# A change to a kernel

A Trainium2 kernel in raw Bass. Each change is traced through the code before it is run; then its result is given, and at the end why.

## The inputs

From the reference program:

~~~python
D_MODEL = 1024
BATCH = 1
SEQ = 256
DEPTH = 2
MEM_LEN = 256
EPS = 1e-6
N_EVEN = (DEPTH + 1) // 2
N_ODD = DEPTH // 2
MLSTM_HEADS = 4
MLSTM_DQK = 64
MLSTM_DV = 128
MLSTM_CHUNK = 64
GATE_SOFTCAP = 15.0
SB_HEADS = 4
SB_DH = 128
SB_BLOCK = 128
GDN_HEADS = 8
GDN_DK = 128
GDN_DV = 128
GDN_CONV = 4
GDN_CHUNK = 64
XA_HEADS = 4
XA_DH = D_MODEL // XA_HEADS
D_FF = 4 * D_MODEL
ML_QK = MLSTM_HEADS * MLSTM_DQK
ML_V = MLSTM_HEADS * MLSTM_DV
SB_W = SB_HEADS * SB_DH
AB_SIZES = (ML_QK, ML_QK, ML_V, ML_V, MLSTM_HEADS, MLSTM_HEADS, SB_W, SB_W, SB_W)
AB_IN = sum(AB_SIZES)
AB_OUT = ML_V + SB_W
GDN_QK = GDN_HEADS * GDN_DK
GDN_VW = GDN_HEADS * GDN_DV
GDN_CONV_CH = 2 * GDN_QK + GDN_VW
C_SIZES = (GDN_CONV_CH, GDN_VW, GDN_HEADS, GDN_HEADS)
C_IN = sum(C_SIZES)
N_MIXERS = 2
N_POOL_LAYERS = (DEPTH + 1) // 2
N_ATTN_LAYERS = DEPTH // 2
POOL_WINDOWS = (2, 4, 8, 16)
N_POOL_GROUPS = len(POOL_WINDOWS)
POOL_GC = D_MODEL // N_POOL_GROUPS
HEAD_DIM = 64
N_KV_HEADS = 4
def setup_inputs(seed=0):
    out = dict(first_inputs(seed))
    for name, value in second_inputs(seed + 1).items():
        if name != "x":
            out[name + "_2"] = value
    return out
def setup_inputs(seed=0):
    import zlib
    import numpy as np
    out = dict(_drawn_inputs(seed))
    spreads = {}
    factors = {'ab_b_i': 8.0,
     'ab_head_gain': 5.332,
     'c_head_gain': 7.505,
     'xa_norm': 8.0,
     'mem_norm': 8.0,
     'pool_b_2': 2.81,
     'attn_b_qkv_2': 4.14,
     'ffn_conv_b_2': 3.289}
    for name, (base, spread) in spreads.items():
        noise = np.random.default_rng([zlib.crc32(name.encode()), seed]).standard_normal(out[name].shape)
        drawn = base * np.exp(spread * noise) if base else spread * noise
        out[name] = jnp.asarray(drawn.astype(out[name].dtype))
    for name, factor in factors.items():
        out[name] = (out[name] * factor).astype(out[name].dtype)
    return out
~~~

## The kernel

This version passes the check below. Parts that the changes do not touch are left out, as marked.

~~~python
import math
import numpy as np
import concourse.bass as bass
from concourse import mybir
from contextlib import ExitStack
F32 = mybir.dt.float32
F32R = mybir.dt.float32r
ACT = mybir.ActivationFunctionType
ALU = mybir.AluOpType
AX = mybir.AxisListType
ds = bass.ds
P = 128
T = 256
TT = T // P
D = 1024
KT = D // P
RING = 4
NEG = -1e30
EPS = 1e-6
LEVELS = 7
WINDOWS = (2, 4, 8, 16)
SWA_HEADS = 16
FF = 4096
# ... lines 24 to 29 stand in the diff
def shape_constants():
    i, j = np.arange(P)[:, None], np.arange(P)[None, :]
    parts = {}
    parts["ident"] = i == j
    parts["ones"] = np.ones((P, P))
    parts["suffix"] = i >= j
    parts["causal_min"] = np.concatenate([np.where(i <= j, 0, NEG), np.zeros((P, P))], 1)
    parts["causal_add"] = np.where(i <= j, 0, NEG)
    parts["strict"] = i < j
    parts["strict_min"] = np.where(i < j, 0, NEG)
    for b in range(LEVELS):
        parts[f"level{b}"] = ((i >> (b + 1)) == (j >> (b + 1))) & (((i >> b) & 1) == 0) & (((j >> b) & 1) == 1)
    for h in range(8):
        parts[f"select{h}"] = np.repeat(i == h, P, 1)
    parts["unit_col"] = np.repeat(np.arange(79)[None, :] == 39, P, 0)
    s, t = np.arange(T)[:, None], np.arange(T)[None, :]
    for w in WINDOWS:
# ... lines 47 to 54 stand in the diff
        arrays.append(v.astype(np.float32))
        n += v.shape[1]
    return np.ascontiguousarray(np.concatenate(arrays, 1)), at
CONST, CONST_AT = shape_constants()
VECTORS = [
    [("mem_norm", 0, 8), ("mix_norm", 0, 16), ("xa_norm", 0, 16), ("mlp_norm", 0, 16), ("norm_mix_2", 0, 16),
# ... lines 61 to 67 left out
STREAM = [("memkv", 32), ("ab_in", 24), ("ab_o", 8), ("xq0", 8), ("xo0", 8), ("mlp0", 64),
          ("gdn_in", 32), ("gdn_o", 8), ("xq1", 8), ("xo1", 8), ("mlp1", 64),
          ("pool", 2), ("ffn0", 66), ("qkv", 12), ("swa_o", 8), ("ffn1", 66)]
UNIT0, UNITS = {}, 0
for _name, _n in STREAM:
    UNIT0[_name] = UNITS
    UNITS += _n
TURNS = ["mem", "ab", "ab_o", "xq0", "xo0", "mlp0", "gdn", "gdn_o", "xq1", "xo1", "mlp1", "pool", "ffn0", "swa",
# ... lines 76 to 82 stand in the diff
EVACS = [("memkv", 8), ("ab_in", 6), ("xq0", 2), ("gdn_in", 8), ("xq1", 2), ("qkv", 3)]
EVAC0, _n = {}, 0
for _name, _k in EVACS:
    EVAC0[_name] = _n
    _n += _k
def root_at(name):
    n = 0
    for k, (who, signals, _, _) in enumerate(ROOTS):
        n += signals
        if who == name:
            return n, k
    raise KeyError(name)
class Order:
    def __init__(self, eng, sem):
        self.eng, self.sem, self.count, self.turn = eng, sem, 0, 0
    def __call__(self, ins):
        ins.then_inc(self.sem, 1)
        self.count += 1
        self.eng.wait_ge(self.sem, self.turn + self.count)
    def loop(self, i, per):
        self.turn, self.start, self.per = i * per, self.count, per
    def end(self, turns):
        assert self.count - self.start == self.per, (self.count - self.start, self.per)
        self.turn, self.count = 0, self.start + turns * self.per
def program(nc, a, out):
    ctx = ExitStack()
    with ctx:
# ... lines 110 to 113 left out
        def at(name, shape, word, dt=F32):
            n = int(np.prod(shape))
            assert word + n <= SLAB, (name, word + n)
            return nc.alloc_sbuf_tensor_at(name, [P] + list(shape), dt, offset=first + 4 * word)
# ... lines 118 to 121 left out
        PS = ctx.enter_context(nc.psum_tensor("PS", [P, 8, 512], F32))
        x = sb("x", [TT, D])
        xn_at = place[0]
        xn = sb("xn", [TT, D])
        xt_at = place[0]
# ... lines 127 to 135 left out
        ss = sb("ss", [16])
        var = sb("var", [16])
        rstd = sb("rstd", [16])
        inv_ms = sb("inv_ms", [2])
        neghalf = sb("neghalf", [16])
        eps_col = sb("eps_col", [1])
        gbias = sb("gbias", [8])
        ffn_gain = sb("ffn_gain", [2, KT])
        sinks = sb("sinks", [SWA_HEADS])
        vbias = sb("vbias", [256])
        K1 = sb("K1", [KT, T])
        V1 = sb("V1", [TT, D])
        arena_at = place[0]
        shared_at = SLAB - 4096
        K0 = at("K0", [KT, T], shared_at)
        V0 = at("V0", [TT, D], shared_at + 2048)
# ... lines 152 to 157 stand in the diff
                self.tag, self.word, self.end = tag, start, end
            def __call__(self, name, *shape):
                t = at(f"{self.tag}_{name}", list(shape), self.word)
                self.word += (int(np.prod(shape)) + 7) // 8 * 8
                assert self.word <= self.end, (name, self.word - self.end)
                return t
        A = Arena("start")
        vec_rows = A("vec_rows", len(VECTORS), P)
        A = Arena("ab")
        ab_qk = A("qk", 4, T)
        ab_v = A("v", TT, 4, 132)
        ab_og = A("og", TT, 512)
        sb_q, sb_k = A("sq", 4, T), A("sk", 4, T)
        sb_v = A("sv", TT, 512)
# ... lines 172 to 183 left out
        A = Arena("xa")
# ... lines 185 to 188 left out
        A = Arena("mlp", end=shared_at - 4096)
        relu = A("relu", 2, 4, T)
        relu2 = A("relu2", 2, 4, T)
        A = Arena("glu", end=shared_at - 4096)
# ... lines 193 to 196 left out
        A = Arena("gd", end=SLAB)
# ... lines 198 to 207 left out
        A = Arena("gdc", start=over, end=SLAB)
        gd_pad = A("pad", 2, 4, 264)
        gd_acc = A("acc", 2, 4, T)
        gd_sq = [at("gd_sqq", [8, T], over - 2048), at("gd_sqk", [8, T], over - 4096)]
        gd_rows = at("gd_rows", [8, T], xn_at)
        gd_Y = at("gd_Y", [2, 8, P], xt_at)
        gd_S = at("gd_S", [8, P], xt_at + 2048)
        gd_vn = at("gd_vn", [8, P], xt_at + 3072)
        gd_o = xn
        gd_osqt = at("gd_osqt", [2, D], over + 2048)
        A = Arena("gds", start=arena_at + 19472, end=SLAB)
        gd_cols = A("cols", 7, 8)
        gd_eg, gd_beg, gd_kdc, gd_gl = A("eg", 8), A("beg", 8), A("kdc", 8), A("gl", 8)
        gd_nea, gd_last = A("nea", 8), A("last", 8)
        A = Arena("swa")
# ... lines 223 to 229 stand in the diff
        sw_qb = A("qb", 8)
        def C(name):
            n, w = CONST_AT[name]
            return const[:, n:n + w]
# ... lines 234 to 241 left out
        def vec(name, k, i=0):
            b, n = vec_at(name, k)
            return cols[:, b, ds(n + i, 1)] if not isinstance(i, int) else cols[:, b, n + i:n + i + 1]
        ident, ones = C("ident"), C("ones")
# ... lines 246 to 248 left out
        def sem(name):
            return ctx.enter_context(nc.semaphore(name))
        raw_landed = [sem(f"raw_landed{s}") for s in range(RING)]
        hi_done, lo_done, w_used = sem("hi_done"), sem("lo_done"), sem("w_used")
        const_landed, vec_landed, x_landed = sem("const_landed"), sem("vec_landed"), sem("x_landed")
        mem_landed, misc_landed, bc_landed = sem("mem_landed"), sem("misc_landed"), sem("bc_landed")
# ... lines 255 to 261 stand in the diff
        glu_in, glu_conv, glu_silued, glu_mult = sem("glu_in"), sem("glu_conv"), sem("glu_silued"), sem("glu_mult")
        (ab_gates, ab_f, ab_lnf, ab_rows_done, ab_turned, ab_args, ab_decayed, ab_scores, ab_probs, ab_outs, ab_norm,
         ab_sq, ab_mixed) = [sem(f"ab_{n}_s") for n in (
             "gates", "f", "lnf", "rows", "turned", "args", "decayed", "scores", "probs", "outs", "norm", "sq", "mixed")]
        sb_z, sb_kept, sb_lned, sb_sped, sb_cum, sb_arg, sb_w, sb_out = [
            sem(f"sb_{n}_s") for n in ("z", "kept", "ln", "sp", "cum", "arg", "w", "out")]
        xa_scores, xa_max, xa_exp, xa_probs, xa_turned, xa_pt_act, xa_pt_dve = [
            sem(f"xa_{n}_s") for n in ("scores", "max", "exp", "probs", "turned", "pt_act", "pt_dve")]
        (gd_conv, gd_free, gd_gates_s, gd_f, gd_lnf, gd_rows_s, gd_sqd, gd_sums, gd_rooted, gd_logs, gd_colt,
         gd_colk, gd_exps, gd_bcast, gd_args, gd_decayed, gd_kk, gd_qk, gd_vt, gd_tok, gd_scaled, gd_made, gd_masked,
         gd_yps, gd_ysb, gd_xps, gd_xnew, gd_fin_pe, gd_fin_act, gd_fin_dve, gd_mixed, gd_osq_s) = [
             sem(f"gd_{n}_s") for n in (
# ... lines 274 to 281 stand in the diff
        def halves(v, size, which):
            return v.rearrange("p h (a w t) -> p h a w t", w=2, t=size)[:, :, :, which, :]
        block = ctx.enter_context(nc.Block())
# ... lines 285 to 288 left out
        def _(sp):
            def load(u, src, i=0, per=0, halves=False):
                slot, n, _ = slot_of(u, i, per)
                if u >= RING:
                    sp.wait_ge(lo_done, n - RING + 1)
                dst = w_raw[:, slot].rearrange("p k (h n) -> p (k h) n", h=2) if halves else w_raw[:, slot]
                sp.dma_start(dst, src).then_inc(raw_landed[slot], 16)
# ... lines 296 to 330 left out
            sp.dma_start(const[:, :], a["const"]).then_inc(const_landed, 16)
            sp.dma_start(xn[:, :, :], a["mem"][0].rearrange("(t p) n -> p t n", p=P)).then_inc(mem_landed, 16)
            for b, rows in enumerate(VECTORS):
                n = 0
                for who, r0, count in rows:
                    src = a[who]
                    if len(src.shape) == 3:
                        src = src.rearrange("a b c -> (a b c)")
                    elif len(src.shape) == 2:
                        src = src.rearrange("a b -> (a b)")
                    src = src.rearrange("(r c) -> r c", c=P)[r0:r0 + count, :]
                    sp.dma_start(vec_rows[n:n + count, b, :], src).then_inc(vec_landed, 16)
                    n += count
            load_chunk(0, a["xa_wk"][0], 0)
            sp.dma_start(x[:, :, :], a["x"][0].rearrange("(t p) n -> p t n", p=P)).then_inc(x_landed, 16)
            sp.wait_ge(gate_zeroed, 1)
            abg = a["ab_w_in"][0].rearrange("(k p) n -> p k n", p=P)
            cg = a["c_w_in"][0].rearrange("(k p) n -> p k n", p=P)
            with nc.allow_non_contiguous_dma("gate columns and per-partition values"):
                for dst, src in (
# ... lines 351 to 359 left out
                    sp.dma_start(dst, src).then_inc(misc_landed, 16)
# ... lines 361 to 368 left out
            def cross(l):
                load_square(UNIT0[f"xq{l}"], a["xa_wq"][l])
                load_square(UNIT0[f"xo{l}"], a["xa_wo"][l])
                if l == 1:
                    sp.wait_ge(x_updates, X_COUNT["xq1"])
                    for k, who in enumerate(("final_norm", "norm_f_2", "pool_b_2", "pool_scale_2")):
                        src = a[who]
                        if len(src.shape) == 3:
                            src = src.rearrange("a b c -> a (b c)")
                        elif len(src.shape) == 1:
                            src = src.rearrange("(a n) -> a n", a=1)
                        sp.dma_start(bc[:, k, :], src.broadcast_to([P, D])).then_inc(bc_landed, 16)
# ... lines 381 to 384 left out
            def pool():
                for k in range(2):
                    u = UNIT0["pool"] + k
                    sp.wait_ge(lo_done, u - RING + 1)
                    sp.dma_start(w_raw[:, u % RING].rearrange("p g (k n) -> p (g k) n", k=2),
                                 a["pool_w_2"][0, 2 * k:2 * k + 2].rearrange("g (k p) n -> p (g k) n", p=P))\
                        .then_inc(raw_landed[u % RING], 16)
            def swa():
                with sp.Fori(0, 3) as i:
# ... lines 394 to 399 left out
            cross(1)
            load_mlp(UNIT0["mlp1"], a["mlp_w1"][1], a["mlp_w2"][1])
            pool()
# ... lines 403 to 411 stand in the diff
            pool.memset(gate_w[:, :, :, :], 0.0).then_inc(gate_zeroed, 1)
            pool.memset(f32(zeros[:, :]), 0.0).then_inc(pool_set, 1)
# ... lines 414 to 425 stand in the diff
            root("ab")
            root("ab_heads")
            root("xq0")
            root("mlp0")
            pool.wait_ge(x_updates, X_COUNT["gdn"])
            pool.memset(gd_pad[:, 0, :, 0:3], 0.0).then_inc(pool_set, 1)
            pool.memset(gd_pad[:, 1, :, 0:3], 0.0).then_inc(gd_free, 2)
            root("gdn")
            pool.wait_ge(gd_tok, 2)
            pool.wait_ge(gd_exps, 1)
            def by_column(v, column):
                return pool.tensor_tensor(v, v, column.unsqueeze(2).broadcast_to([P, 8, P]), ALU.mult)
            by_column(gd_kd[:, :, :], gd_kdc[:, :]).then_inc(gd_scaled, 1)
            for c in range(2):
                by_column(gd_bv[:, c], gd_cols[:, 2 + c]).then_inc(gd_scaled, 1)
            root("gdn_heads0")
# ... lines 442 to 449 stand in the diff
            root("swa")
            pool.wait_ge(x_updates, X_COUNT["ffn1"])
            pool.memset(glu_pad[:, :, :, 0:2], 0.0).then_inc(pool_set, 1)
            root("ffn1")
            root("final2")
        @block.scalar
        def _(act):
            order = Order(act, act_order)
            nxt = [0]
            def split(u, i=0, per=0):
# ... lines 460 to 463 left out
                act.activation(w_hi[:, slot], w_raw[:, slot], ACT.Copy).then_inc(hi_done, 1)
# ... lines 465 to 471 left out
            def squares(src, dst=None):
                for t in range(TT):
                    act.activation(xn[:, t] if dst is None else dst[:, 4 * t:4 * t + 4].rearrange("p k t -> p (k t)"), src[:, t], ACT.Square,
                                   accum_out=ss[:, t:t + 1]).then_inc(sq_done, 1)
            def activations(turn, gain):
                n = TURNS.index(turn)
                for b in range(4):
                    act.wait_ge(turned, 4 * n + b + 1)
# ... lines 480 to 488 stand in the diff
                act.wait_ge(x_updates, X_COUNT[name])
                squares(x)
            def square_evac(u0, evac, n=2):
# ... lines 492 to 499 left out
            def to_features(dst):
                return lambda i: act.activation(dst[:, ds(4 * i, 4), :].rearrange("p (b k) t -> p b k t", b=2),
                                                PS[:, ds(2 * i, 2), :].rearrange("p b (k t) -> p b k t", k=2), ACT.Copy)
            def to_tokens(dst, func=ACT.Copy):
                return lambda i: act.activation(dst[:, :, ds(512 * i, 512)], PS[:, ds(2 * i, 2), :], func)
# ... lines 505 to 510 stand in the diff
                square_evac(8 * k, kind(dst))
            def ab():
                act.wait_ge(x_landed, 16)
                norm("ab", lambda k: vec("mix_norm", k))
# ... lines 515 to 517 left out
                act.activation(ab_qk[:, 0:2], PS[:, 0, :].rearrange("p (k t) -> p k t", k=2), ACT.Copy)
                act.activation(ab_qk[:, 2:4], PS[:, 1, :].rearrange("p (k t) -> p k t", k=2), ACT.Copy,
                               scale=64 ** -0.5).then_inc(evac_act, 1)
# ... lines 521 to 528 left out
                act.activation(ab_v[:, :, :, 0:128], PS[:, 2:4, :].rearrange("p t (h d) -> p t h d", h=4),
                               ACT.Copy).then_inc(evac_act, 1)
# ... lines 531 to 537 left out
                act.activation(decay[:, :, :], decay[:, :, :], ACT.Exp).then_inc(ab_decayed, 1)
                splits(3)
                chunk_done(u + 15)
                act.activation(sb_q[:, :, :].rearrange("p (b k) t -> p b k t", b=2),
                               PS[:, 2:4, :].rearrange("p b (k t) -> p b k t", k=2), ACT.Copy,
                               scale=128 ** -0.5).then_inc(evac_act, 1)
                splits(1)
                act.wait_ge(ab_norm, 1)
                act.activation(hsq[:, :, :], hmix[:, :, 0:512], ACT.Square).then_inc(ab_sq, 1)
                splits(3)
                chunk_done(u + 19)
                act.activation(sb_k[:, :, :].rearrange("p (b k) t -> p b k t", b=2),
                               PS[:, 0:2, :].rearrange("p b (k t) -> p b k t", k=2), ACT.Copy).then_inc(evac_act, 1)
# ... lines 551 to 557 left out
                act.activation(sb_v[:, :, :], PS[:, 2:4, :], ACT.Copy).then_inc(evac_act, 1)
                act.wait_ge(sb_arg, 1)
                act.activation(sb_ln[:, :, :], sb_zs[:, :, :], ACT.Exp).then_inc(sb_w, 1)
                splits(1)
                act.wait_ge(sb_out, 1)
                act.activation(hmix[:, :, 512:].rearrange("p t (h d) -> p h t d", h=4),
                               PS[:, 0:4, :].rearrange("p h (t d) -> p h t d", t=2)[:, :, :, 0:128],
                               ACT.Copy).then_inc(ab_mixed, 1)
                activations("ab_o", lambda k: vec("ab_head_gain", k) if k < 4 else one_col)
                splits(8)
            def cross(l):
                late_norm(f"xq{l}", lambda k: vec("xa_norm", 8 * l + k))
                square_evac(UNIT0[f"xq{l}"], to_features(xa_q))
                def copy_pt(h):
                    act.wait_ge(xa_turned, 4 * l + h + 1)
                    act.activation(xa_pt[:, h], PS[:, h, :].rearrange("p (m t) -> p m t", m=2),
                                   ACT.Copy).then_inc(xa_pt_act, 1)
                for h in range(4):
                    act.wait_ge(xa_max, 4 * l + h + 1)
                    for t in range(TT):
                        act.activation(xa_p[:, h, t], PS[:, 4 + h, t * T:t * T + T], ACT.Exp, scale=xa_rs[:, t:t + 1],
                                       bias=xa_nm[:, 2 * h + t:2 * h + t + 1],
                                       accum_out=xa_s[:, 2 * h + t:2 * h + t + 1]).then_inc(xa_exp, 1)
# ... lines 581 to 584 left out
            def mlp(l):
# ... lines 586 to 588 left out
                def hidden(c, q, u_last, i, per):
# ... lines 590 to 594 left out
                    act.activation(hid_hi[:, q], relu[:, q], ACT.Square).then_inc(hid_hi_done, 1)
# ... lines 596 to 611 left out
            def glu(l):
# ... lines 613 to 617 left out
                def hidden(c, q, u_last, i, per, fill):
                    chunk_done(u_last, i, per)
                    src = PS[:, 2 * q:2 * q + 2, :].rearrange("p b (k t) -> p b k t", k=2)
# ... lines 621 to 632 left out
                    act.activation(hid_hi[:, q, 0:2], glu_prod[:, q], ACT.Copy).then_inc(hid_hi_done, 1)
# ... lines 634 to 653 left out
            def gdn():
# ... lines 655 to 672 left out
                for b in range(2):
                    act.activation(gd_sq[b][:, :, :], gd_qkv[:, 8 * b:8 * b + 8], ACT.Square).then_inc(gd_sqd, 1)
# ... lines 675 to 680 left out
                act.activation(gd_kd[:, :, :].rearrange("p (b k) t -> p b k t", b=2),
                               PS[:, 0:2, :].rearrange("p b (k t) -> p b k t", k=4), ACT.Copy).then_inc(gd_tok, 1)
                act.activation(gd_bv[:, :, :, :].rearrange("p c (b k) t -> p (c b) k t", k=4),
                               PS[:, 2:6, :].rearrange("p b (k t) -> p b k t", k=4), ACT.Copy).then_inc(gd_tok, 1)
# ... lines 685 to 696 left out
                act.activation(gd_kdc[:, :], gd_gl[:, :], ACT.Exp).then_inc(gd_exps, 1)
                act.wait_ge(gd_args, 1)
                act.activation(gd_U[:, :, :, :], gd_U[:, :, :, :], ACT.Exp).then_inc(gd_decayed, 1)
                splits(2)
                act.wait_ge(gd_args, 2)
                act.activation(gd_E[:, :, :, :], gd_E[:, :, :, :], ACT.Exp).then_inc(gd_decayed, 1)
                splits(1)
                chunk_done(u0 + 31)
                act.activation(gd_gate[:, :, 512:D], PS[:, 2:4, :], ACT.Silu).then_inc(evac_act, 1)
                splits(1)
                with act.Fori(0, LEVELS - 1) as i:
                    for g in range(2):
                        act.wait_ge(gd_yps, 2 * i + (g + 1))
                        act.activation(gd_Y[:, g].rearrange("p (b k) t -> p b k t", b=2), group_banks(g, 0),
                                       ACT.Copy).then_inc(gd_ysb, 1)
                for n, (dst, bank) in enumerate(((gd_vn, 0), (gd_S, 4), (gd_vn, 0))):
                    act.wait_ge(gd_fin_pe, n + 1 if n < 2 else 4)
                    act.activation(dst[:, :, :].rearrange("p (b k) t -> p b k t", b=2),
                                   PS[:, bank:bank + 2, :].rearrange("p b (k t) -> p b k t", k=4),
                                   ACT.Copy).then_inc(gd_fin_act, 1)
                    if n == 1:
                        order(act.activation(gd_o[:, 0].rearrange("p (b n) -> p b n", b=2), PS[:, 2:4, :], ACT.Copy))
                        act.activation(gd_osqt[:, 0], gd_o[:, 0], ACT.Square).then_inc(gd_osq_s, 1)
                act.wait_ge(gd_fin_pe, 5)
                act.activation(gd_o[:, 1].rearrange("p (b n) -> p b n", b=2), PS[:, 4:6, :], ACT.Copy).then_inc(gd_fin_act, 1)
                act.wait_ge(gd_fin_dve, 2)
                act.activation(gd_osqt[:, 1], gd_o[:, 1], ACT.Square).then_inc(gd_osq_s, 1)
                activations("gdn_o", lambda k: vec("c_head_gain", 0))
# ... lines 725 to 732 stand in the diff
                u0 = UNIT0["qkv"]
                act.wait_ge(sw_den, 1)
                for c in range(2):
                    splits(3)
                    chunk_done(u0 + 4 * c + 3)
                    for f in range(4):
                        last = act.activation(sw_q[:, 4 * c + f], PS[:, 2 * (c % 2) + f // 2, (f % 2) * T:(f % 2) * T + T],
                                              ACT.Identity, scale=0.125, bias=sw_qb[:, 4 * c + f:4 * c + f + 1])
# ... lines 741 to 744 left out
                for g in range(4):
                    r = slice(64 * (g % 2), 64 * (g % 2) + 64)
                    b, n = vec_at("attn_b_qkv_2", 8 + g // 2)
                    for half in range(2):
                        last = act.activation(sw_k[64 * half:64 * half + 64, g], PS[r, 0, (g // 2) * T:(g // 2) * T + T],
# ... lines 750 to 766 stand in the diff
            cross(0)
            mlp(0)
            gdn()
# ... lines 770 to 775 left out
            act.wait_ge(x_updates, X_COUNT["final2"])
            squares(x)
        @block.vector
        def _(dve):
# ... lines 780 to 790 left out
            def activations(turn, gain):
                n = TURNS.index(turn)
                for k in range(KT):
                    dve.wait_ge(xt_hi, 8 * n + 2 * (k // 2) + 2)
                    dve.scalar_tensor_tensor(XTl[:, k], PS[:, 4 + k // 2, (k % 2) * T:(k % 2) * T + T], gain(k),
# ... lines 796 to 803 stand in the diff
            def late_norm(name, gain):
                activations(name, gain)
            def square_splits(u0, n=2):
# ... lines 807 to 810 left out
            def square_add(u0):
                with dve.Fori(0, 2) as i:
# ... lines 813 to 816 left out
                    dve.tensor_tensor(xs, PS[:, ds(2 * i, 2), :], xs, ALU.add).then_inc(x_updates, 1)
                    split(u0 + RING + 3, i, 4)
                nxt[0] += 8
            def wide_add(u_last, late=None):
                if late:
                    dve.wait_ge(rstd_done, root_at(late)[1] + 1)
                    dve.tensor_tensor(inv_ms[:, :], rstd[:, 0:2], rstd[:, 0:2], ALU.mult).then_inc(squared, 1)
                    dve.wait_ge(squared, 1 if late == "mlp0" else 2)
                splits(3)
                dve.wait_ge(w_used, u_last + 1)
                for t in range(TT):
                    xs = x[:, t].rearrange("p (b n) -> p b n", b=2)
                    y = PS[:, 4 + 2 * t:6 + 2 * t, :]
                    if late:
                        add = dve.scalar_tensor_tensor(xs, y, inv_ms[:, t:t + 1], xs, ALU.mult, ALU.add)
                    else:
                        add = dve.tensor_tensor(xs, y, xs, ALU.add)
                    add.then_inc(x_updates, 1)
# ... lines 835 to 847 left out
            def ab():
# ... lines 849 to 853 left out
                dve.tensor_scalar(ab_rows[0:4, 1], PS[32:36, 7, 0:T], gbias[32:36, 0:1], None, ALU.add).then_inc(ab_f, 1)
# ... lines 855 to 888 left out
                dve.tensor_reduce(ss[:, 0:8], hsq[:, :, :].rearrange("p t (h d) -> p (t h) d", h=4), AX.X,
                                  ALU.add).then_inc(sq_done, 1)
# ... lines 891 to 900 left out
                dve.wait_ge(rstd_done, root_at("ab_heads")[1] + 1)
# ... lines 902 to 911 left out
            def cross(l):
                late_norm(f"xq{l}", lambda k: vec("xa_norm", 8 * l + k))
                square_splits(UNIT0[f"xq{l}"])
                dve.wait_ge(rstd_done, root_at(f"xq{l}")[1] + 1)
                dve.tensor_scalar(xa_rs[:, 0:2], rstd[:, 0:2], 1 / 16, None, ALU.mult)
                order(dve.tensor_scalar(xa_rs[:, 2:4], rstd[:, 0:2], -1 / 16, None, ALU.mult))
                def maxima(h):
                    dve.wait_ge(xa_scores, 4 * l + h + 1)
                    m = slice(2 * h, 2 * h + 2)
                    order(dve.tensor_reduce(xa_m[:, m], PS[:, 4 + h, :].rearrange("p (t s) -> p t s", t=2), AX.X,
                                            ALU.max))
                    dve.tensor_tensor(xa_nm[:, m], xa_m[:, m], xa_rs[:, 2:4], ALU.mult).then_inc(xa_max, 1)
                def normalise(h):
                    dve.wait_ge(xa_exp, 8 * l + 2 * h + 2)
                    order(dve.reciprocal(xa_r[:, 2 * h:2 * h + 2], xa_s[:, 2 * h:2 * h + 2]))
                    for t in range(TT):
                        last = dve.tensor_scalar(xa_p[:, h, t], xa_p[:, h, t], xa_r[:, 2 * h + t:2 * h + t + 1], None, ALU.mult)
                    last.then_inc(xa_probs, 1)
# ... lines 930 to 1016 left out
            def gdn():
# ... lines 1018 to 1056 left out
                dve.scalar_tensor_tensor(R[0:8, 5], R[0:8, 2], 0.5, R[0:8, 6], ALU.mult, ALU.add).then_inc(gd_logs, 1)
# ... lines 1058 to 1098 left out
                    dve.tensor_tensor(gd_XT[:, g], wide_mask("ident"), gd_um[:, g], ALU.subtract)
                    dve.wait_ge(gd_xps, g + 1)
                    dve.tensor_tensor(four(gd_X[:, g]), C("ident").unsqueeze(1).unsqueeze(1).broadcast_to([P, 2, 4, P]),
                                      group_banks(g, 0), ALU.subtract).then_inc(gd_xnew, 1)
# ... lines 1103 to 1125 left out
                def mixed(c):
# ... lines 1127 to 1129 left out
                    dve.tensor_reduce(ss[:, 0:8], gd_osqt[:, c].rearrange("p (h d) -> p h d", h=8), AX.X,
                                      ALU.add).then_inc(sq_done, 1)
                    dve.wait_ge(rstd_done, root_at(f"gdn_heads{c}")[1] + 1)
                    dve.tensor_tensor(gd_o[:, c].rearrange("p (h d) -> p h d", h=8), gate.rearrange("p (h d) -> p h d", h=8),
                                      rstd[:, 0:8].unsqueeze(2).broadcast_to([P, 8, P]), ALU.mult).then_inc(gd_mixed, 1)
# ... lines 1135 to 1138 left out
                for h in range(8):
                    o = gd_o[:, 1, h * P:(h + 1) * P]
                    last = dve.scalar_tensor_tensor(o, PS[:, 6 + h // 4, (h % 4) * P:(h % 4) * P + P], gd_eg[:, h:h + 1], o,
                                                    ALU.mult, ALU.add)
                last.then_inc(gd_fin_dve, 1)
                dve.wait_ge(gd_fin_dve, 2)
                mixed(1)
                activations("gdn_o", lambda k: vec("c_head_gain", 0))
# ... lines 1147 to 1157 stand in the diff
                    s = slice(512 * c, 512 * c + 512)
                    dve.wait_ge(w_used, UNIT0["pool"] + c + 1)
                    order(dve.tensor_tensor(xn[:, :, s], PS[:, 2 * c:2 * c + 2, :],
                                            bc[:, 2, s].unsqueeze(1).broadcast_to([P, 2, 512]), ALU.add))
                    order(dve.tensor_tensor(xn[:, :, s], xn[:, :, s], bc[:, 3, s].unsqueeze(1).broadcast_to([P, 2, 512]),
                                            ALU.mult))
                    dve.tensor_tensor(x[:, :, s], x[:, :, s], xn[:, :, s], ALU.add).then_inc(x_updates, 1)
            def swa():
                norm("swa", lambda k: vec("norm_mix_2", 8 + k))
                b, n = vec_at("attn_b_qkv_2", 0)
                dve.tensor_scalar(sw_qb[:, :], cols[:, b, n:n + 8], 0.125, None, ALU.mult).then_inc(sw_den, 1)
                u0 = UNIT0["qkv"]
                splits(12)
# ... lines 1171 to 1201 stand in the diff
            cross(0)
            mlp(0)
            gdn()
            cross(1)
# ... lines 1206 to 1210 left out
            dve.wait_ge(rstd_done, root_at("final2")[1] + 1)
            for t in range(TT):
                dve.scalar_tensor_tensor(xn[:, t], x[:, t], rstd[:, t:t + 1], bc[:, 1], ALU.mult, ALU.mult)\
                    .then_inc(xn_ready, 1)
        @block.tensor
        def _(pe):
            mm = pe.matmul
            def kt_pair_wait(turn, j):
                pe.wait_ge(xt_lo, 8 * TURNS.index(turn) + 2 * j + 2)
# ... lines 1220 to 1233 left out
            def feature_unit(slot, j, bank, i, tiles=4):
                for k in range(2):
                    kt = 2 * j + k
                    for f in range(tiles):
                        if isinstance(i, int):
                            dst = PS[:, bank + 2 * i + f // 2, (f % 2) * T:(f % 2) * T + T]
                        else:
                            dst = PS[:, ds(bank + 2 * i + f // 2, 1), (f % 2) * T:(f % 2) * T + T].rearrange("p a n -> p (a n)")
# ... lines 1242 to 1245 left out
            def chunk(u, turn, unit, bank, bank_i=0, i=0, per=0):
                for j in range(4):
                    slot, n, _ = slot_of(u + j, i, per)
                    if turn:
                        kt_pair_wait(turn, j)
                    pe.wait_ge(lo_done, n + 1)
                    unit(slot, j, bank, bank_i).then_inc(w_used, 1)
            def square(u0, turn, unit):
                with pe.Fori(0, 2) as i:
                    chunk(u0, turn, unit, 0, i, i, 4)
            def turn(name, src=xn, wait=lambda b: None):
                for b in range(4):
                    wait(b)
                    for k in range(2):
                        for t in range(TT):
                            f = 2 * b + k
                            last = pe.transpose(PS[:, 4 + b, k * T + t * P:k * T + t * P + P],
                                                src[:, t, f:D:KT] if name in ("ffn0", "ffn1") else
                                                src[:, t, f * P:f * P + P], ident)
# ... lines 1265 to 1272 stand in the diff
                for k in range(KT):
                    mm(PS[0:width, 7, 0:T], gate_w[:, which, k, 0:width], f32(XTh[:, k]), start=k == 0, stop=False)
                    last = mm(PS[0:width, 7, 0:T], gate_w[:, which, k, 0:width], f32(XTl[:, k]), start=False, stop=k == KT - 1)
# ... lines 1276 to 1278 left out
            for b, rows in enumerate(VECTORS):
                n = sum(count for _, _, count in rows)
                last = pe.transpose(PS[:, b // 4, (b % 4) * P:(b % 4) * P + n], vec_rows[0:n, b, :], ident[0:n, 0:n])
            last.then_inc(vec_turned, 1)
            norm("mem")
# ... lines 1284 to 1349 left out
            def cross(l):
# ... lines 1351 to 1365 left out
                for h in range(4):
# ... lines 1367 to 1371 left out
                    last.then_inc(turned, 1)
                square(UNIT0[f"xo{l}"], f"xo{l}", token_unit)
            def wide(name, n, wu):
                u0, h0 = UNIT0[name], HID0[name]
                def second(u, c, q, i, per):
                    pe.wait_ge(hid_lo_done, c + (h0 + 1))
                    for j in range(wu):
                        slot, nn, _ = slot_of(u + j, i, per)
                        pe.wait_ge(lo_done, nn + 1)
                        half = j % 2
# ... lines 1382 to 1525 left out
            def pool():
                pe.wait_ge(xn_ready, 2 * NORMS.index("pool") + 2)
                for b in range(4):
# ... lines 1529 to 1534 left out
                    last.then_inc(turned, 1)
                pe.wait_ge(evac_act, EVAC0["xq1"] + 2)
                for c in range(2):
                    u = UNIT0["pool"] + c
                    pe.wait_ge(lo_done, u + 1)
                    for g in range(2):
                        grp = 2 * c + g
                        kt_pair_wait("pool", grp)
# ... lines 1543 to 1548 left out
            def swa():
# ... lines 1550 to 1554 left out
                for j in range(4):
# ... lines 1556 to 1558 left out
                    for k in range(2):
                        kt = 2 * j + k
                        for t in range(TT):
                            s = slice(t * P, t * P + P)
                            last = three(PS[:, 1, t * T:t * T + T], XTh[:, kt, s], XTl[:, kt, s], w_hi[:, slot, k, T:512],
                                         w_lo[:, slot, k, T:512], kt == 0 and t == 0, kt == KT - 1)
                    last.then_inc(w_used, 1)
# ... lines 1566 to 1572 stand in the diff
                        q, k = sw_q[r, h // 2], sw_k[r, grp]
                        mm(PS[:, 4 + j, 0:P], q[:, 0:P], k[:, 0:P], start=True, stop=True)
                        last = mm(PS[:, 4 + j, P:384], q[:, P:T], k[:, 0:T], start=True, stop=True)
                    last.then_inc(sw_scores, 1)
                scores(0)
                pe.wait_ge(v_kept, 1)
                for grp in range(4):
                    if grp + 1 < 4:
                        scores(grp + 1)
                    pe.wait_ge(sw_probs, grp + 1)
                    if grp:
# ... lines 1584 to 1590 stand in the diff
                    for h in range(4 * b, 4 * b + 4):
                        f, r = h // 2, slice(64 * (h % 2), 64 * (h % 2) + 64)
                        o = (f % 2) * T
                        v = [sw_v[:, s, 64 * (h // 4):64 * (h // 4) + 64] for s in range(2)]
# ... lines 1595 to 1597 left out
                    last.then_inc(turned, 1)
# ... lines 1599 to 1627 left out
~~~

## The check

Each version is built for the chip and then run in the instruction-level simulator with its race detector on. The run must end, and the outputs must be finite and agree with the reference within bounds. A version can fail by a data race, a semaphore race, a deadlock, NaN or inf, wrong values, a read of memory that it has not written, or a refusal by the build. The simulator fills memory that was never written with NaN and refuses most reads of bytes that still belong to an earlier tile. The race detector takes semaphore waits and drains, with what follows from them, as order. Queue order serves between TensorE's matmuls and transposes, except in the row-tile case below; on another engine it does not order a compute instruction's write after an earlier compute instruction's read, whatever the distance. It also counts as data races, when nothing orders them, two engines on one PSUM bank and 32-partition quadrant, reads included; two matmuls from different row tiles of one tiling mode into one bank and quadrant; and two Pool instructions in which different Q7 cores both read or both write the same 16 partitions, the cores being counted from each operand's start partition. A wait on an engine's compute instruction covers its earlier compute instructions. Most reads of SBUF or PSUM bytes last written under another tensor's name are refused, padding included.

## Change 1, to the kernel above

~~~diff
--- before.py
+++ after.py
@@ -24,6 +24,7 @@
 GLU = 2816
 HID0 = {"mlp0": 0, "mlp1": FF // 512, "ffn0": 2 * (FF // 512), "ffn1": 2 * (FF // 512) + GLU // 256}
 NORMS = ["mem", "ab", "gdn", "pool", "ffn0", "swa", "ffn1"]
+NORMS_ACT = [name for name in NORMS if name != "pool"]
 XN_LAST = 2 * len(NORMS) + 2
 POOL_SET = {"start": 3, "ab": 4, "gdn": 5, "ffn0": 6, "ffn1": 7}
 MISC = 16 * 11
@@ -47,8 +48,7 @@
         m = ((s <= t) & (s > t - w)) / np.minimum(t + 1, w) - (s == t)
         parts[f"pool{w}"] = np.concatenate([m[:P], m[P:, P:]], 1)
     dist = np.concatenate([i - j, i + P - j, i - j], 1)
-    parts["dist"] = dist
-    parts["band_add"] = np.where((dist >= 0) & (dist < P), 0, NEG)
+    parts["dist"] = np.where((dist >= 0) & (dist < P), dist, -NEG)
     at, arrays, n = {}, [], 0
     for name, v in parts.items():
         at[name] = (n, v.shape[1])
@@ -76,7 +76,7 @@
          "swa_o", "ffn1"]
 ROOTS = [("mem", 2, 2, 1 / D), ("ab", 2, 2, 1 / D), ("ab_heads", 1, 8, 1 / 128), ("xq0", 2, 2, 1 / D),
          ("mlp0", 2, 2, 1 / D), ("gdn", 2, 2, 1 / D), ("gdn_heads0", 1, 8, 1 / 128), ("gdn_heads1", 1, 8, 1 / 128), ("xq1", 2, 2, 1 / D),
-         ("mlp1", 2, 2, 1 / D), ("final1", 2, 2, 1 / D), ("pool", 2, 2, 1 / D), ("ffn0", 2, 2, 1 / D),
+         ("mlp1", 2, 2, 1 / D), ("final1", 4, 2, 1 / D), ("ffn0", 2, 2, 1 / D),
          ("swa", 2, 2, 1 / D), ("ffn1", 2, 2, 1 / D), ("final2", 2, 2, 1 / D)]
 X_COUNT = {"ab": 0, "xq0": 2, "mlp0": 4, "gdn": 6, "xq1": 8, "mlp1": 10, "final1": 12, "pool": 14, "ffn0": 16,
            "swa": 18, "ffn1": 20, "final2": 22}
@@ -152,6 +152,7 @@
         bc = at("bc", [4, D], shared_at)
         hid_hi = at("hid_hi", [2, 4, T], shared_at - 4096, F32R)
         hid_lo = at("hid_lo", [2, 4, T], shared_at - 2048, F32R)
+        sq_junk = at("sq_junk", [2 * KT, T], xt_at)
         K_of, V_of = [K0, K1], [V0, V1]
         class Arena:
             def __init__(self, tag, start=arena_at, end=shared_at):
@@ -223,7 +224,7 @@
         sw_q = A("q", KT, T)
         sw_k = A("k", 4, T)
         sw_v = A("v", TT, T)
-        sw_s = A("s", 4, 384)
+        sw_s = A("s", 2, 4, 384)
         sw_pt = A("pt", 16, 384)
         sw_m, sw_nm, sw_sum = A("m", 2, 16), A("nm", 2, 16), A("sum", 2, 16)
         sw_es, sw_r = A("es", 2, 16), A("r", 2, 16)
@@ -255,7 +256,8 @@
         out_landed, gate_zeroed, pool_set = sem("out_landed"), sem("gate_zeroed"), sem("pool_set")
         vec_turned, vec_kept = sem("vec_turned"), sem("vec_kept")
         x_updates, evac_act, v_kept = sem("x_updates"), sem("evac_act"), sem("v_kept")
-        sq_done, rstd_done, xn_ready, squared = sem("sq_done"), sem("rstd_done"), sem("xn_ready"), sem("squared")
+        sq_done, rstd_done, xn_ready, squared, gained = sem("sq_done"), sem("rstd_done"), sem("xn_ready"), sem("squared"), sem("gained")
+        xn_ready_act = sem("xn_ready_act")
         turned, xt_hi, xt_lo = sem("turned"), sem("xt_hi"), sem("xt_lo")
         act_order, dve_order, pool_order = sem("act_order"), sem("dve_order"), sem("pool_order")
         hid_in, hid_hi_done, hid_lo_done = sem("hid_in"), sem("hid_hi_done"), sem("hid_lo_done")
@@ -274,8 +276,8 @@
                  "conv", "free", "gates", "f", "lnf", "rows", "sqd", "sums", "rooted", "logs", "colt", "colk",
                  "exps", "bcast", "args", "decayed", "kk", "qk", "vt", "tok", "scaled", "made", "masked", "yps", "ysb",
                  "xps", "xnew", "fin_pe", "fin_act", "fin_dve", "mixed", "osq")]
-        sw_scores, sw_max, sw_exp, sw_probs, sw_turned, sw_pted, sw_den = [
-            sem(f"sw_{n}_s") for n in ("scores", "max", "exp", "probs", "turned", "pted", "den")]
+        sw_scores, sw_max, sw_exp, sw_probs, sw_turned, sw_pted, sw_den, sw_kept = [
+            sem(f"sw_{n}_s") for n in ("scores", "max", "exp", "probs", "turned", "pted", "den", "kept")]
         def group_banks(g, b):
             lo = 4 * (1 - g) + b
             return PS[:, lo:lo + 2, :].rearrange("p b (k t) -> p b k t", k=4)
@@ -403,9 +405,10 @@
             load_glu(UNIT0["ffn0"], a["ffn_w_in_2"][0], a["ffn_w_out_2"][0])
             swa()
             load_glu(UNIT0["ffn1"], a["ffn_w_in_2"][1], a["ffn_w_out_2"][1])
-            sp.wait_ge(xn_ready, XN_LAST)
-            sp.dma_start(out[0].rearrange("(t p) n -> p t n", p=P), xn[:, :, :]).then_inc(out_landed, 16)
-            sp.wait_ge(out_landed, 16)
+            for t in range(TT):
+                sp.wait_ge(xn_ready, XN_LAST - 1 + t)
+                sp.dma_start(out[0, t * P:t * P + P, :], xn[:, t, :]).then_inc(out_landed, 16)
+            sp.wait_ge(out_landed, 16 * TT)
         @block.gpsimd
         def _(pool):
             order = Order(pool, pool_order)
@@ -414,12 +417,16 @@
             pool.memset(neghalf[:, :], -0.5).then_inc(pool_set, 1)
             pool.memset(eps_col[:, :], EPS).then_inc(pool_set, 1)
             pool.wait_ge(pool_set, POOL_SET["start"])
-            def root(name):
+            def root(name, last=True):
                 signals, k = root_at(name)
                 _, _, n, scale = ROOTS[k]
                 pool.wait_ge(sq_done, signals)
                 order(pool.tensor_scalar(var[:, :n], ss[:, :n], scale, EPS, ALU.mult, ALU.add))
-                pool.tensor_tensor(rstd[:, :n], var[:, :n], neghalf[:, :n], ALU.pow).then_inc(rstd_done, 1)
+                power = pool.tensor_tensor(rstd[:, :n], var[:, :n], neghalf[:, :n], ALU.pow)
+                if last:
+                    power.then_inc(rstd_done, 1)
+                else:
+                    order(power)
             root("mem")
             pool.wait_ge(vec_kept, 1)
             pool.memset(ab_v[:, :, :, 128:129], 1.0).then_inc(pool_set, 1)
@@ -442,8 +449,12 @@
             root("gdn_heads1")
             root("xq1")
             root("mlp1")
-            root("final1")
-            root("pool")
+            root("final1", last=False)
+            order(pool.tensor_tensor(var[:, 2:4], rstd[:, 0:2], rstd[:, 0:2], ALU.mult))
+            order(pool.tensor_tensor(var[:, 2:4], var[:, 2:4], ss[:, 2:4], ALU.mult))
+            order(pool.tensor_scalar(var[:, 2:4], var[:, 2:4], 1 / D, EPS, ALU.mult, ALU.add))
+            order(pool.tensor_tensor(rstd[:, 2:4], var[:, 2:4], neghalf[:, 2:4], ALU.pow))
+            pool.tensor_tensor(rstd[:, 4:6], rstd[:, 2:4], rstd[:, 0:2], ALU.mult).then_inc(rstd_done, 1)
             pool.wait_ge(x_updates, X_COUNT["ffn0"])
             pool.memset(glu_pad[:, :, :, 0:2], 0.0).then_inc(pool_set, 1)
             root("ffn0")
@@ -480,9 +491,15 @@
                     for k in (2 * b, 2 * b + 1):
                         act.activation(XTh[:, k], PS[:, 4 + b, (k % 2) * T:(k % 2) * T + T], ACT.Copy,
                                        scale=gain(k)).then_inc(xt_hi, 1)
+            def scale_rows(name, src):
+                act.wait_ge(rstd_done, root_at(name)[1] + 1)
+                for half in range(2):
+                    s = slice(512 * half, 512 * half + 512)
+                    act.activation(xn[:, 1, s], src[:, 1, s], ACT.Copy, scale=rstd[:, 1:2]).then_inc(xn_ready_act, 1)
             def norm(name, gain):
                 act.wait_ge(x_updates, X_COUNT[name])
                 squares(x)
+                scale_rows(name, x)
                 activations(name, gain)
             def late_norm(name, gain):
                 activations(name, gain)
@@ -505,6 +522,7 @@
             splits(4)
             act.wait_ge(mem_landed, 16)
             squares(xn, dst=K0)
+            scale_rows("mem", xn)
             act.wait_ge(vec_kept, 1)
             activations("mem", lambda k: vec("mem_norm", k))
             for k, (dst, kind) in enumerate(((K0, to_features), (V0, to_tokens), (K1, to_features), (V1, to_tokens))):
@@ -725,8 +743,12 @@
                 splits(8)
             def pool():
                 act.wait_ge(x_updates, X_COUNT["final1"])
-                squares(x)
-                norm("pool", lambda k: vec("norm_mix_2", k))
+                squares(x, dst=sq_junk)
+                for t in range(TT):
+                    act.wait_ge(gained, t + 1)
+                    act.activation(sq_junk[:, 8 + 4 * t:12 + 4 * t].rearrange("p k t -> p (k t)"), xn[:, t], ACT.Square,
+                                   accum_out=ss[:, 2 + t:3 + t]).then_inc(sq_done, 1)
+                activations("pool", lambda k: vec("norm_mix_2", k))
                 splits(2)
             def swa():
                 norm("swa", lambda k: vec("norm_mix_2", 8 + k))
@@ -750,17 +772,24 @@
                                               ACT.Identity, bias=cols[r, b, n:n + 1])
                 last.then_inc(evac_act, 1)
                 splits(1)
-                for grp in range(4):
+                def exps(grp):
                     act.wait_ge(sw_max, grp + 1)
-                    for t in range(2):
-                        act.activation(sw_es[:, t, 4 * grp:4 * grp + 4], sw_es[:, t, 4 * grp:4 * grp + 4], ACT.Exp)
+                    es = sw_es[:, :, 4 * grp:4 * grp + 4]
+                    act.activation(es, es, ACT.Exp)
+                    for t, s in ((0, slice(0, P)), (1, slice(P, 384))):
                         for j in range(4):
                             h = 4 * grp + j
-                            v = sw_s[:, j, 0:128] if t == 0 else sw_s[:, j, 128:384]
+                            v = sw_s[:, grp % 2, j, s]
                             act.activation(v, v, ACT.Exp, bias=sw_nm[:, t, h:h + 1],
                                            accum_out=sw_sum[:, t, h:h + 1]).then_inc(sw_exp, 1)
+                def copy_out(grp):
                     act.wait_ge(sw_turned, grp + 1)
                     act.activation(sw_pt[:, 4 * grp:4 * grp + 4], PS[:, 0:4, 0:384], ACT.Copy).then_inc(sw_pted, 1)
+                exps(0)
+                for grp in range(1, 4):
+                    exps(grp)
+                    copy_out(grp - 1)
+                copy_out(3)
                 activations("swa_o", lambda k: one_col)
                 splits(8)
             ab()
@@ -796,8 +825,9 @@
                                              f32(XTh[:, k]), ALU.mult, ALU.subtract).then_inc(xt_lo, 1)
             def scale_rows(name, src):
                 dve.wait_ge(rstd_done, root_at(name)[1] + 1)
-                for t in range(TT):
-                    dve.tensor_scalar(xn[:, t], src[:, t], rstd[:, t:t + 1], None, ALU.mult).then_inc(xn_ready, 1)
+                for half in range(2):
+                    s = slice(512 * half, 512 * half + 512)
+                    dve.tensor_scalar(xn[:, 0, s], src[:, 0, s], rstd[:, 0:1], None, ALU.mult).then_inc(xn_ready, 1)
             def norm(name, gain):
                 scale_rows(name, x)
                 activations(name, gain)
@@ -1147,11 +1177,15 @@
                 square_add(UNIT0["gdn_o"])
             def pool():
                 dve.wait_ge(bc_landed, 64)
+                for t in range(TT):
+                    dve.wait_ge(x_updates, X_COUNT["final1"] - 1 + t)
+                    dve.tensor_tensor(xn[:, t], x[:, t], bc[:, 0], ALU.mult).then_inc(gained, 1)
                 dve.wait_ge(rstd_done, root_at("final1")[1] + 1)
+                for t in range(TT):
+                    dve.tensor_scalar(xn[:, t], xn[:, t], rstd[:, 4 + t:5 + t], None, ALU.mult).then_inc(xn_ready, 1)
                 for t in range(TT):
                     dve.scalar_tensor_tensor(x[:, t], x[:, t], rstd[:, t:t + 1], bc[:, 0], ALU.mult, ALU.mult)\
                         .then_inc(x_updates, 1)
-                scale_rows("pool", x)
                 activations("pool", lambda k: vec("norm_mix_2", k))
                 splits(2)
                 for c in range(2):
@@ -1171,31 +1205,37 @@
                 dve.wait_ge(w_used, u0 + 12)
                 dve.tensor_tensor(sw_v[:, :, :], PS[:, 1, :].rearrange("p (t n) -> p t n", t=2),
                                   vbias[:, :].unsqueeze(1).broadcast_to([P, 2, T]), ALU.add).then_inc(v_kept, 1)
-                for grp in range(4):
-                    hs = slice(4 * grp, 4 * grp + 4)
+                def maxima(grp):
+                    hs, v = slice(4 * grp, 4 * grp + 4), sw_s[:, grp % 2]
                     dve.wait_ge(sw_scores, grp + 1)
-                    if grp:
-                        dve.wait_ge(sw_turned, grp)
+                    if grp >= 2:
+                        dve.wait_ge(sw_turned, grp - 1)
                     for j in range(4):
                         h = 4 * grp + j
-                        last = dve.scalar_tensor_tensor(sw_s[:, j], C("dist"), -float(2.0 ** (-8.0 / SWA_HEADS * (h + 1))),
+                        last = dve.scalar_tensor_tensor(v[:, j], C("dist"), -float(2.0 ** (-8.0 / SWA_HEADS * (h + 1))),
                                                         PS[:, 4 + j, 0:384], ALU.mult, ALU.add)
-                    order(last)
-                    order(dve.tensor_tensor(sw_s[:, :, :], sw_s[:, :, :],
-                                            C("band_add").unsqueeze(1).broadcast_to([P, 4, 384]), ALU.add))
-                    dve.tensor_reduce(sw_m[:, 0, hs], sw_s[:, :, 0:128], AX.X, ALU.max)
-                    order(dve.tensor_reduce(sw_m[:, 1, hs], sw_s[:, :, 128:384], AX.X, ALU.max))
+                    last.then_inc(sw_kept, 1)
+                    dve.wait_ge(sw_kept, grp + 1)
+                    dve.tensor_reduce(sw_m[:, 0, hs], v[:, :, 0:128], AX.X, ALU.max)
+                    order(dve.tensor_reduce(sw_m[:, 1, hs], v[:, :, 128:384], AX.X, ALU.max))
                     sk = sinks[:, hs].unsqueeze(1).broadcast_to([P, 2, 4])
                     order(dve.tensor_tensor(sw_m[:, :, hs], sw_m[:, :, hs], sk, ALU.max))
                     dve.tensor_scalar(sw_nm[:, :, hs], sw_m[:, :, hs], -1.0, None, ALU.mult)
                     dve.tensor_tensor(sw_es[:, :, hs], sk, sw_m[:, :, hs], ALU.subtract).then_inc(sw_max, 1)
+                def normalise(grp):
+                    hs, v = slice(4 * grp, 4 * grp + 4), sw_s[:, grp % 2]
                     dve.wait_ge(sw_exp, 8 * grp + 8)
                     order(dve.tensor_tensor(sw_r[:, :, hs], sw_sum[:, :, hs], sw_es[:, :, hs], ALU.add))
                     order(dve.reciprocal(sw_r[:, :, hs], sw_r[:, :, hs]))
                     for t, s in ((0, slice(0, 128)), (1, slice(128, 384))):
-                        last = dve.tensor_tensor(sw_s[:, :, s], sw_s[:, :, s],
+                        last = dve.tensor_tensor(v[:, :, s], v[:, :, s],
                                                  sw_r[:, t, hs].unsqueeze(2).broadcast_to([P, 4, s.stop - s.start]), ALU.mult)
                     last.then_inc(sw_probs, 1)
+                maxima(0)
+                for grp in range(1, 4):
+                    maxima(grp)
+                    normalise(grp - 1)
+                normalise(3)
                 activations("swa_o", lambda k: one_col)
                 square_add(UNIT0["swa_o"])
             ab()
@@ -1265,8 +1305,12 @@
                     last.then_inc(turned, 1)
             def norm(name):
                 if name in NORMS:
-                    pe.wait_ge(xn_ready, 2 * NORMS.index(name) + 2)
-                    turn(name)
+                    n, m = 2 * NORMS.index(name), 2 * NORMS_ACT.index(name)
+                    def halves_there(b):
+                        half = 1 if name in ("ffn0", "ffn1") else b // 2
+                        pe.wait_ge(xn_ready, n + half + 1)
+                        pe.wait_ge(xn_ready_act, m + half + 1)
+                    turn(name, xn, halves_there)
                 else:
                     turn(name, x, lambda b: pe.wait_ge(x_updates, X_COUNT[name] - 1 + b // 2))
             def gates(which, width):
@@ -1566,7 +1610,7 @@
                 pe.wait_ge(evac_act, e + 3)
                 def scores(grp):
                     if grp:
-                        pe.wait_ge(sw_max, grp)
+                        pe.wait_ge(sw_kept, grp)
                     for j in range(4):
                         h = 4 * grp + j
                         r = slice(64 * (h % 2), 64 * (h % 2) + 64)
@@ -1584,7 +1628,7 @@
                         pe.wait_ge(sw_pted, grp)
                     for j in range(4):
                         for b in range(3):
-                            last = pe.transpose(PS[:, j, b * P:b * P + P], sw_s[:, j, b * P:b * P + P], ident)
+                            last = pe.transpose(PS[:, j, b * P:b * P + P], sw_s[:, grp % 2, j, b * P:b * P + P], ident)
                     last.then_inc(sw_turned, 1)
                 pe.wait_ge(sw_pted, 4)
                 for b in range(4):
~~~

### Trace

1. Hunks in order.
- `NORMS_ACT` is `NORMS` without "pool".
- Constant "dist" takes in the band mask; "band_add" goes (384 words fewer).
- `ROOTS`: "final1" takes 4 signals, "pool" is gone.
- `sq_junk` [16,256] at `xt_at`; `sw_s` becomes [2,4,384].
- Semaphores `gained`, `xn_ready_act`, `sw_kept` are new.
- Output: two DMAs, one per token tile.
- Pool `root` gets `last`; five Pool instructions follow "final1" on `var[2:4]`, `rstd[2:6]`.
- ACT `scale_rows` writes `xn[:,1]` in two halves, also for "mem"; DVE's writes `xn[:,0]`.
- ACT and DVE `pool()` are rewritten around x·gain.
- ACT, DVE and PE swa loops are pipelined over slots `grp % 2`.
- PE `norm` waits by halves; `scores` waits `sw_kept`.

2. Counts of `xn_ready`. DVE gives 2 each for mem, ab, gdn, pool, ffn0, swa, ffn1 (14), then 2 at the end: 16. `XN_LAST` = 2·7+2 = 16. The output waits are 15 and 16, matching `xn[:,0]` and `xn[:,1]`. PE's pool waits 2·3+2 = 8, the second tensor_scalar of DVE's `pool()`. `xn_ready_act` skips pool: ffn0 has m = 6, so it waits for 8 after mem, ab and gdn gave 6. `out_landed` is waited at its full 32, so an interleaving of the two DMAs is harmless.

3. Does each transpose find its columns? For b = 0,1, f runs 0..3, columns 0..511, half 0; b = 2,3 use half 1. The strided `f:D:KT` of ffn0/ffn1 crosses both halves, and `half = 1` there waits for both from both engines. Columns match waits.

4. In-place "mem": ACT squares read `xn` and write K0, then ACT overwrites `xn[:,1]`, DVE `xn[:,0]`. Could DVE overwrite before ACT has read? Both wait `rstd_done` 1, which follows Pool's wait on `sq_done` 2. That round trip also orders ACT's own overwrite. For the other norms ACT's junk squares into `xn` pass through the same chain.

5. ACT is a new reader of `rstd[:,1:2]`. Does a later root overwrite it early? mem→ab, ffn0→swa and swa→ffn1 wait for later ACT squares. After "ab", `ab_heads` is signalled by a DVE reduce of `hsq`, which ACT produces later, after `ab_norm`; the reduce's own wait is left out, but it must follow `ab_sq` to have its data. After "gdn", the reduce reads `gd_osqt`, also an ACT product. Those put the reads first. `ACT.Copy` with a [P,1] scale is already the form used with `gain(k)`.

6. `sq_junk` covers 4096 words from `xt_at`; gd_Y, gd_S and gd_vn show the same extent (2048+1024+1024). Rows 0..7 take x squares, 8..15 gained squares. Earlier readers are mlp1's matmuls: ACT waits `x_updates` 12, which DVE gives after `w_used` for the last unit. For the later XT writes, ACT waits `turned`, PE waits `xn_ready`, DVE waited `rstd_done`, Pool waited all four `sq_done`. DVE's XTl writes follow the same root. All eight k of both are rewritten before matmuls read them, so no foreign name remains.

7. The arithmetic. With g the gain and r1 the first root, y = x·g·r1. Pool forms r1², times ss[2:4] = Σ(xg)², times 1/D plus EPS, power −0.5 gives r2; `rstd[:,4:6]` = r2·r1, and `xn` = x·g·r1·r2. That is the norm of y. Each Pool step before the last is passed to `order`, so every read follows its write. The last gives the only `rstd_done`, and `root_at("final1")` counts one root. Later roots shift down together since "pool" left the list; total signals remain 4.

8. DVE in `pool()`: reads of x after `wait_ge(x_updates, 11 + t)`, bc after 64. It overwrites `xn[:,t]` with the scaled value only after `rstd_done`, hence after ACT's Square of `xn` and the `gained` wait. The x update follows the same root, so ACT's reads of x are finished.

9. A removed wait needs care: ACT formerly waited `x_updates` 14, which ordered DVE's x writes before DVE's final read of x. Who orders them now? The x writes precede DVE's XTl instructions; PE waits `xt_lo` through `kt_pair_wait("pool", grp)`, gives `w_used`, and DVE waits `w_used`. A wait on an engine's compute instruction covers its earlier compute instructions, and the two `order` calls on `xn` cover them again. The RAW is ordered.

10. Swa slots. `maxima(0)` writes slot 0, `maxima(1)` slot 1. `maxima(2)` waits `sw_turned` 1, so group 0's transposes have read slot 0; `maxima(3)` waits 2. ACT's exponentials of that slot precede `sw_probs`, hence `sw_turned`.

11. PSUM. `scores(1)` waits `sw_kept` 1, given by the last of four DVE reads of banks 4..7. The reductions now read SBUF only, after their own `sw_kept` wait. Transposes use banks 0..3 and wait `sw_pted` grp before reuse, while ACT copies them. With DVE in 4..7 and ACT in 0..3 in these loops, no bank meets both of them.

12. Cycle? DVE: max0, max1, norm0, max2, norm1, max3, norm2, norm3. ACT: exp0, exp1, copy0, exp2, copy1, exp3, copy2, copy3. PE: sc0, sc1, tr0, sc2, tr1, sc3, tr2, tr3. norm0 needs exp0; tr0 needs norm0; sc2 needs max1; max2 needs sc2 and tr0; norm1 needs exp1; tr1 needs norm1 and copy0 (after exp1, tr0); sc3 needs max2; max3 needs sc3 and tr1; tr2 needs norm2 and copy1, which needs exp2 and tr1; norm3 needs exp3, which needs max3. Every edge points backwards. `sw_exp` reaches 8·grp+8 from ACT alone.

13. Mask values. Smallest slope is 2⁻⁸: −1e30/256 = −3.9e27, largest about −7e29; both finite. Each query has distance 0 in range, so the max is real and masked entries become exp of a vast negative, 0. At query block 0 only `i - j` is used; block 1 uses the other two columns.

14. Space: swa is 2048+1024+512+3072+6144+160+8 = 12968 words. The gds arena shows SLAB − arena_at at least 19472+104 = 19576, so up to `shared_at` there are at least 15480. It fits. It may overlap `hid_hi`; ffn0's hid reads end before `x_updates` 18, and ffn1's hid writes follow swa_o's adds, so both borders are ordered.

15. Forecast: no fault is found in the printed lines. The riskiest access is DVE's late read of x after the removed wait on 14; `pe.wait_ge` on `xt_lo` followed by DVE's `w_used` wait closes it. Next is reuse of `sw_s` slots, closed by `wait_ge(sw_turned, grp - 1)`. Residual risk lies in left-out lines. The version should pass.

Verdict before the run: it passes the check (chance of passing: 88 in 100).

### Result

The version passed the check.

## Why change 1 passed

A near version failed with a data race:

~~~text
RaceCondition: Single-core race (core 0)
READ(x_49) without proper synchronization with prior op WRITE(x_49) which is DVE instruction #676, but this READ is only synchronized with DVE instructions through #672.
Prior Instruction I-4944 : DVE TensorScalarPtr wait:S[w_used]>=264 out=[dt.float32@x_49_set:[[2048, 128], [1, 1024]]] in=[dt.float32@PS_set+2048:[[4096, 128], [1, 1024]], dt.float32@inv_ms_63_set:[[2, 128], [1, 1]], dt.float32@x_49_set:[[2048, 128], [1, 1024]]] op0=AluOpType.mult reverse0=False op1=AluOpType.add reverse1=False apply_transpose=False is_tensor_scalar_addr=False is_scalar_tensor_tensor=True is_tensor_tensor_scan=False negate_second_output=False  update:S[x_updates]++1
[cut]
~~~

From that version to this one:

~~~diff
--- before.py
+++ after.py
@@ -153,5 +153,5 @@
         hid_hi = at("hid_hi", [2, 4, T], shared_at - 4096, F32R)
         hid_lo = at("hid_lo", [2, 4, T], shared_at - 2048, F32R)
-        sq_junk = at("sq_junk", [KT, T], xt_at)
+        sq_junk = at("sq_junk", [2 * KT, T], xt_at)
         K_of, V_of = [K0, K1], [V0, V1]
         class Arena:
@@ -747,5 +747,5 @@
                 for t in range(TT):
                     act.wait_ge(gained, t + 1)
-                    act.activation(sq_junk[:, 4 * t:4 * t + 4].rearrange("p k t -> p (k t)"), xn[:, t], ACT.Square,
+                    act.activation(sq_junk[:, 8 + 4 * t:12 + 4 * t].rearrange("p k t -> p (k t)"), xn[:, t], ACT.Square,
                                    accum_out=ss[:, 2 + t:3 + t]).then_inc(sq_done, 1)
                 activations("pool", lambda k: vec("norm_mix_2", k))
@@ -1179,4 +1179,5 @@
                 dve.wait_ge(bc_landed, 64)
                 for t in range(TT):
+                    dve.wait_ge(x_updates, X_COUNT["final1"] - 1 + t)
                     dve.tensor_tensor(xn[:, t], x[:, t], bc[:, 0], ALU.mult).then_inc(gained, 1)
                 dve.wait_ge(rstd_done, root_at("final1")[1] + 1)
~~~

The easiest place to break is DVE's new early read of `x` in `pool()`. In the kernel before the change, DVE first touched `x` there after `rstd_done` for "final1". That root needs `sq_done`, whose ACT squares wait for `x_updates` 12, so the adds were covered. The new product `xn[:, t] = x[:, t] * bc[:, 0]` runs before any root. Its line `dve.wait_ge(x_updates, X_COUNT["final1"] - 1 + t)` waits for 11 and then 12, the two increments of mlp1's `wide_add`.

The near version lacks that line; `bc_landed` 64 orders `bc`, not mlp1's adds to `x`. Its message names the prior write: DVE #676 with an `inv_ms` operand, `PS_set+2048` (512·4, bank 4) and `update:S[x_updates]++1`. That is `wide_add` at t = 0. The reader was synchronized only through #672. The message does not print the reader; likely it is the `gained` multiply at t = 0.

The deciding rule comes from the message and the check: DVE queue order is no order for this read. The VectorE page agrees that DRAIN does not make a same-engine read-after-write safe. It also measured that one intervening DVE op removed the staleness, and the t = 1 add stands between these two, so visible harm on a chip is not run.

The junk rows also differ between the versions, but the message does not concern them.

The trace in hindsight. The forecast was right. None of the steps fails. Step 8 decided it: it puts the reads of `x` after `wait_ge(x_updates, 11 + t)`, recounted as 12 − 1 + t, so 11 and 12. It gives this half a sentence and does not say that queue order alone would fail. Step 15 ranks the late read of `x` as riskiest, while the near run broke on the early one. Step 6 places the two sets of squares in rows 0..7 and 8..15, which are disjoint. Recounted and holding: `XN_LAST` 16, the swa total 12968, the bound 15480. Step 5 rests partly on a left-out wait before the reduce of `hsq`; the pass settles that doubt for the checker only.

To carry over. When a DVE read is moved ahead of the semaphore chain that used to cover it, check that a wait on the completion of the DVE write it depends on stands before it; here a wait on `bc` did not serve for `x`.
